# A change to a kernel

A Trainium2 kernel in Tile. Each change is traced through the code before it is run; then its result is given, and at the end why.

## The inputs

From the reference program:

~~~python
D_MODEL = 1024
BATCH = 1
SEQ = 256
DEPTH = 2
HEAD_DIM = 64
N_DIFF_HEADS = 4
DIFF_V_DIM = 2 * HEAD_DIM
DIFF_QK = N_DIFF_HEADS * 2 * HEAD_DIM
DIFF_WIDTH = N_DIFF_HEADS * DIFF_V_DIM
N_FOX_HEADS = 8
FOX_WIDTH = N_FOX_HEADS * HEAD_DIM
N_BUCKETS = 32
MAX_DISTANCE = 128
Q_BLOCK = 128
N_KEYS = 128
N_EXPERTS = N_KEYS * N_KEYS
PEER_HEADS = 8
PEER_TOPK = 16
PEER_QDIM = 256
PEER_HALF = PEER_QDIM // 2
TOKEN_BLOCK = 128
EPS = 1e-6
IN_SIZES = (DIFF_QK, DIFF_QK, DIFF_WIDTH, FOX_WIDTH, FOX_WIDTH, FOX_WIDTH, N_FOX_HEADS, D_MODEL, D_MODEL)
IN_WIDTH = sum(IN_SIZES)
CTX_LEN = 256
GRID_W = 64
N_MOD = 9
D_FF = 2816
FNET_GROUPS = 4
FNET_GROUP_DIM = 128
FNET_DIM = FNET_GROUPS * FNET_GROUP_DIM
NA_HEADS = 8
NA_HEAD_DIM = 64
NA_DIM = NA_HEADS * NA_HEAD_DIM
NA_KH = 8
NA_KW = 16
AB_IN_DIM = FNET_DIM + 3 * NA_DIM
AB_OUT_DIM = FNET_DIM + NA_DIM
MLA_HEADS = 8
MLA_NOPE = 128
MLA_ROPE = 64
MLA_V = 128
MLA_Q_RANK = 384
MLA_KV_RANK = 128
ROPE_BASE = 10000.0
def setup_inputs(seed=0):
    out = dict(first_inputs(seed))
    for name, value in second_inputs(seed + 1).items():
        if name != "x":
            out[name + "_2"] = value
    return out
def setup_inputs(seed=0):
    import zlib
    import numpy as np
    out = dict(_drawn_inputs(seed))
    spreads = {}
    factors = {'b_forget': 2.676,
     'diff_subln_g': 4.432,
     'norm2_g': 6.366,
     'final_norm_g': 2.815,
     'norm_g_2': 8.0,
     'ab_rpb_2': 8.0,
     'mla_g_q_2': 8.0,
     'mla_g_kv_2': 26.296,
     'final_g_2': 7.883}
    for name, (base, spread) in spreads.items():
        noise = np.random.default_rng([zlib.crc32(name.encode()), seed]).standard_normal(out[name].shape)
        drawn = base * np.exp(spread * noise) if base else spread * noise
        out[name] = __import__('jax').numpy.asarray(drawn.astype(out[name].dtype))
    for name, factor in factors.items():
        out[name] = (out[name] * factor).astype(out[name].dtype)
    return out
~~~

## The kernel

This version passes the check below. Parts that the changes do not touch are left out, as marked.

~~~python
import math
from contextlib import ExitStack
import concourse.bass as bass
import concourse.tile as tile
from concourse import mybir
F32 = mybir.dt.float32
F32R = mybir.dt.float32r
U32 = mybir.dt.uint32
AF = mybir.ActivationFunctionType
ALU = mybir.AluOpType
AX = mybir.AxisListType
NEG = -1.0e30
EPS = 1e-6
DEPTH = 2
DFF_CH = 22
ADA = dict(gate=5, norm2=0, na=9, ffn=3, mixe=3)
AHEAD, NAT, NAT0 = 17, 15, 10
SMB, SBB, PSM = 4, 4, (2, 1, 1)
MIXSPLIT = lambda nc, i: None
class Emit:
    def __init__(self, tc, ctx, a):
        self.tc, self.nc, self.ctx, self.a = tc, tc.nc, ctx, a
        nc = self.nc
        self.const = ctx.enter_context(tc.tile_pool(name="const", bufs=1))
        self.ring = ctx.enter_context(tc.tile_pool(name="ring", bufs=1))
        self.ps = ctx.enter_context(tc.tile_pool(name="psum", bufs=4, space=bass.MemoryType.PSUM))
        self.small = ctx.enter_context(tc.tile_pool(name="small", bufs=4))
    def sec(self, n):
        pass
    def phase_psum(self, es, name, **bufs):
        self.pp = es.enter_context(self.tc.tile_pool(name="ps_" + name, bufs=1, space=bass.MemoryType.PSUM,
                                                     reuse_waits="tile"))
        self.pbufs = bufs
    def psum(self, shape, tag):
        return self.pp.tile(shape, F32, tag=tag, name=tag, bufs=self.pbufs[tag])
    def psg(self, shape):
        return self.ps.tile(shape, F32, tag="A", name="A")
    def load(self, src, n):
        raw = self.ring.tile([128, 2048], F32, tag="raw", name="raw", bufs=3)
        self.nc.sync.dma_start(raw[:, :n], src)
        return raw
    def split(self, raw, n, eng=None):
        nc = self.nc
        hi = self.ring.tile([128, 2048], F32R, tag="hi", name="hi", bufs=2)
        lo = self.ring.tile([128, 2048], F32R, tag="lo", name="lo", bufs=2)
        for o in range(0, n, 1024):
            c = slice(o, min(n, o + 1024))
            nc.scalar.activation(hi[:, c], raw[:, c], AF.Copy)
            e = eng[o // 1024] if isinstance(eng, tuple) else eng or nc.vector
            e.tensor_tensor(lo[:, c], raw[:, c], hi[:, c].bitcast(F32), op=ALU.subtract)
        return hi, lo
    def weights(self, src, n, eng=None):
        return self.split(self.load(src, n), n, eng)
    def mm3(self, out, l, r, first, last):
        nc = self.nc
        nc.tensor.matmul(out, l[0], r[0], start=first, stop=False)
        nc.tensor.matmul(out, l[0], r[1], start=False, stop=False)
        nc.tensor.matmul(out, l[1], r[0], start=False, stop=last)
    def hilo(self, hi, lo, src):
        self.nc.scalar.activation(hi, src, AF.Copy)
        self.nc.vector.tensor_tensor(lo, src, hi.bitcast(F32), op=ALU.subtract)
    def rstd(self, ss, n, d):
        nc = self.nc
        m = self.small.tile([128, n], F32, tag="rm%d" % n, name="rm")
        nc.vector.tensor_scalar(m, ss, 1.0 / d, EPS, op0=ALU.mult, op1=ALU.add)
        r = self.small.tile([128, n], F32, tag="rr%d" % n, name="rr")
        nc.gpsimd.tensor_tensor(r, m, self.mhalf[:, :n], op=ALU.pow)
        return r
    def gbcast(self, pool, src, n, tag):
        t = pool.tile([128, n], F32, tag=tag, name=tag)
        self.nc.gpsimd.dma_start(t, src.partition_broadcast(128))
        return t
    def constants(self):
        nc, a, c = self.nc, self.a, self.const
        kp = c.tile([128, 364], F32, name="kpack")
# ... lines 76 to 83 left out
        self.iota = c.tile([128, 128], F32, name="iota")
        nc.gpsimd.iota(self.iota, pattern=[[1, 128]], base=0, channel_multiplier=0,
                       allow_small_or_imprecise_dtypes=True)
        self.ones = c.tile([128, 128], F32, name="ones")
        nc.vector.memset(self.ones, 1.0)
        self.mhalf = c.tile([128, 8], F32, name="mhalf")
        nc.vector.memset(self.mhalf, -0.5)
        self.mods = [c.tile([128, 72, 2], F32, name="mods%d" % l) for l in range(DEPTH)]
    def norm_tok(self, pool, X, g, hT, raw=None):
        nc = self.nc
        xg, dg = {}, []
        for tb in range(2):
            ss = []
            for b in range(2):
                c = slice(512 * b, 512 * b + 512)
                junk = pool.tile([128, 512], F32, tag="nsqj", name="nsqj", bufs=2)
                s_ = self.small.tile([128, 1], F32, tag="ss%d" % b, name="ss")
                nc.scalar.activation(junk, X[:, tb, c], AF.Square, accum_out=s_)
                ss.append(s_)
                xg[tb, b] = pool.tile([128, 512], F32, tag="njunk", name="xg", bufs=4)
                nc.vector.tensor_tensor(xg[tb, b], X[:, tb, c], g[:, c], op=ALU.mult)
            m0 = self.small.tile([128, 1], F32, tag="nm0", name="nm0")
            nc.vector.tensor_scalar(m0, ss[0], 1.0 / 1024, EPS, op0=ALU.mult, op1=ALU.add)
            m = self.small.tile([128, 1], F32, tag="nm1", name="nm1")
            nc.vector.tensor_scalar(m, ss[1], 1.0 / 1024, m0, op0=ALU.mult, op1=ALU.add)
            r = self.small.tile([128, 1], F32, tag="nr1", name="nr1")
            nc.gpsimd.tensor_tensor(r, m, self.mhalf[:, :1], op=ALU.pow)
            d = pool.tile([128, 128], F32, tag="ndiag", name="ndiag", bufs=2)
            nc.vector.tensor_scalar(d, self.ident, r, None, op0=ALU.mult)
            dg.append(d)
        for b in range(2):
            for tb in range(2):
                p = self.psg([128, 4, 128])
                for q in range(4):
                    nc.tensor.matmul(p[:, q, :], xg[tb, b][:, 128 * q:128 * q + 128], dg[tb], start=True, stop=True)
                sl = (slice(None), slice(4 * b, 4 * b + 4), slice(128 * tb, 128 * tb + 128))
                if hT is not None:
                    self.hilo(hT[0][sl], hT[1][sl], p)
                if raw is not None:
                    nc.vector.tensor_copy(raw[sl], p)
    def ada_setup(self):
        nc, a, c = self.nc, self.a, self.const
        self.ada_todo = [(l, nb) for l in range(DEPTH) for nb in range(18)]
        self.sc = c.tile([128, 8, 32], F32, name="adasc")
        nc.vector.memset(self.sc, 0.0)
        nc.scalar.activation(self.sc[:, :, 0:2], self.cv, AF.Silu)
    def ada(self, n):
        for _ in range(min(n, len(self.ada_todo))):
            self.ada_block(*self.ada_todo.pop(0))
    def ada_block(self, l, nb):
        nc, a = self.nc, self.a
        p = self.psg([128, 512])
        for kh in range(2):
            w = self.load(a["ada_w"][l, nb, kh], 2048)
            for cidx in range(4):
                nc.tensor.matmul(p[32 * cidx:32 * cidx + 32, :], self.sc[:, 4 * kh + cidx, :],
                                 w[:, 512 * cidx:512 * cidx + 512], start=kh == 0, stop=kh == 1,
                                 tile_position=(0, 32 * cidx))
        e = self.small.tile([128, 512], F32, tag="adae", name="adae", bufs=2)
        nc.scalar.activation(e, p, AF.Copy)
        p2 = self.psg([128, 4, 2])
        for q in range(4):
            nc.tensor.matmul(p2[:, q, :], e[:, 128 * q:128 * q + 128], self.adasel, start=True, stop=True)
        nc.vector.tensor_tensor(self.mods[l][:, 4 * nb:4 * nb + 4, :], p2,
                                self.adab[:, l, 4 * nb:4 * nb + 4].unsqueeze(2).to_broadcast([128, 4, 2]),
                                op=ALU.add)
    def softmax_rows(self, pool, ps, mask, nk, tag):
        nc = self.nc
        sb = pool.tile([128, 256], F32, tag=tag, name="sb", bufs=SBB)
        mx = pool.tile([128, 1], F32, tag="mx", name="mx", bufs=SMB)
        nc.vector.tensor_tensor_reduce(sb[:, :nk], ps, mask, 1.0, -3.0e38, ALU.add, ALU.max, mx)
        nm = pool.tile([128, 1], F32, tag="nm", name="nm", bufs=SMB)
        nc.vector.tensor_scalar(nm, mx, -1.0, None, op0=ALU.mult)
        s = pool.tile([128, 1], F32, tag="sm", name="sm", bufs=SMB)
        nc.scalar.activation(sb[:, :nk], sb[:, :nk], AF.Exp, bias=nm, accum_out=s)
        r = pool.tile([128, 1], F32, tag="sr", name="sr", bufs=SMB)
        nc.vector.reciprocal(r, s)
        return sb, r
    def mixer1(self, l, X):
        nc, a, tc = self.nc, self.a, self.tc
        lam_init = 0.8 - 0.6 * math.exp(-0.3 * l)
        with ExitStack() as es:
            P = es.enter_context(tc.tile_pool(name="mix%d" % l, bufs=1, reuse_waits="tile"))
            self.phase_psum(es, "mix%d" % l, S=PSM[0], T=PSM[1], Y=PSM[2])
            row = P.tile([128, 1424], F32, name="row")
            (nc.sync if l == 0 else nc.gpsimd).dma_start(row, a["mixrow"][l].partition_broadcast(128))
            g1, lam, subg, bfb = row[:, 0:1024], row[:, 1024:1280], row[:, 1280:1408], row[:, 1408:1424]
            pack = P.tile([128, 2560], F32, name="pack")
            nc.gpsimd.dma_start(pack, a["mixpack"][l])
            biasd = pack[:, 0:1536].rearrange("p (h k) -> p h k", h=4)
            maskf = pack[:, 1536:1920]
            tri = pack[:, 1920:2432].rearrange("p (b k) -> p b k", b=2)
            wffr = pack[:, 2432:2560].rearrange("p (k n) -> p k n", k=8)
            hT = (P.tile([128, 8, 256], F32R, name="hTh"), P.tile([128, 8, 256], F32R, name="hTl"))
            self.sec("m1norm")
            self.norm_tok(P, X, g1, hT)
            lp = P.tile([128, 2, 64], F32, name="lp")
            lv = lam.rearrange("p (a b d) -> p a b d", a=2, b=2)
            nc.vector.tensor_tensor(lp, lv[:, :, 0, :], lv[:, :, 1, :], op=ALU.mult)
            ls2 = P.tile([128, 2], F32, name="ls2")
            nc.vector.tensor_reduce(ls2, lp, axis=AX.X, op=ALU.add)
            nc.scalar.activation(ls2, ls2, AF.Exp)
            nlam = P.tile([128, 1], F32, name="nlam")
# ... lines 187 to 189 left out
            def fm_pair(i):
                w = self.weights(a["w_in_fm"][l, i], 2048, MIXSPLIT(nc, i))
                p = self.psg([128, 2, 256])
                for c in range(2):
                    for k in range(8):
                        o = (c * 8 + k) * 128
                        self.mm3(p[:, c, :], (w[0][:, o:o + 128], w[1][:, o:o + 128]),
                                 (hT[0][:, k, :], hT[1][:, k, :]), k == 0, k == 7)
                return p
            def tm_block(i):
                ps = [self.psg([128, 512]) for _ in range(2)]
                for kh in range(2):
                    w = self.weights(a["w_in_tm"][l, 2 * i + kh], 2048, MIXSPLIT(nc, 4 * i))
                    for tb in range(2):
                        for k4 in range(4):
                            k = 4 * kh + k4
                            ts = slice(128 * tb, 128 * tb + 128)
                            ws = slice(512 * k4, 512 * k4 + 512)
                            self.mm3(ps[tb], (hT[0][:, k, ts], hT[1][:, k, ts]), (w[0][:, ws], w[1][:, ws]),
                                     k == 0, k == 7)
                return ps
            qk = {}
            for nm in ("d", "f"):
                qT = P.tile([128, 4, 256], F32, name="qT" + nm)
                kP = P.tile([128, 4, 2, 256], F32, name="kP" + nm)
                nc.gpsimd.memset(kP[64:128, :, 0, :], 0.0)
                nc.gpsimd.memset(kP[0:64, :, 1, :], 0.0)
                qk[nm] = (qT, kP)
            vtok = {nm: P.tile([128, 2, 512], F32, name="v" + nm) for nm in ("d", "f")}
            self.sec("m1misc")
            def project(gi, nm):
# ... lines 221 to 225 left out
                for i in range(2):
                    p = fm_pair(4 * gi + 2 + i)
                    nc.vector.tensor_copy(kP[0:64, 2 * i:2 * i + 2, 0, :], p[0:64])
                    nc.vector.tensor_copy(kP[64:128, 2 * i:2 * i + 2, 1, :], p[64:128])
                ps = tm_block(gi)
                for tb in range(2):
                    nc.scalar.activation(vtok[nm][:, tb, :], ps[tb], AF.Copy)
            project(0, "d")
            wffh = P.tile([128, 8, 16], F32R, name="wffh")
            wffl = P.tile([128, 8, 16], F32R, name="wffl")
            self.hilo(wffh, wffl, wffr)
            pf = self.psum([128, 2, 16], "Y")
            for tb in range(2):
                for k in range(8):
                    ts = slice(128 * tb, 128 * tb + 128)
                    self.mm3(pf[:, tb, :], (hT[0][:, k, ts], hT[1][:, k, ts]),
                             (wffh[:, k, :], wffl[:, k, :]), k == 0, k == 7)
            sh = [128, 2, 16]
            z = P.tile(sh, F32, name="fz")
            nc.vector.tensor_tensor(z, pf, bfb.unsqueeze(1).to_broadcast(sh), op=ALU.add)
            az = P.tile(sh, F32, name="faz")
            nc.vector.scalar_tensor_tensor(az, z, -1.0, z, op0=ALU.mult, op1=ALU.max)
            ez = P.tile(sh, F32, name="fez")
            nc.scalar.activation(ez, az, AF.Exp, scale=-1.0)
            u1 = P.tile(sh, F32, name="fu1")
            nc.vector.tensor_scalar(u1, ez, 1.0, None, op0=ALU.add)
            d1 = P.tile(sh, F32, name="fd1")
            nc.vector.tensor_scalar(d1, u1, -1.0, None, op0=ALU.add)
            nc.vector.tensor_tensor(d1, ez, d1, op=ALU.subtract)
            ru = P.tile(sh, F32, name="fru")
            nc.vector.reciprocal(ru, u1)
            nc.vector.tensor_tensor(d1, d1, ru, op=ALU.mult)
            lu = P.tile(sh, F32, name="flu")
            nc.scalar.activation(lu, u1, AF.Ln)
            nc.vector.tensor_tensor(lu, lu, d1, op=ALU.add)
            lsg = P.tile([128, 2, 128], F32, name="flsg")
            nc.gpsimd.memset(lsg, 0.0)
            nc.vector.scalar_tensor_tensor(lsg[:, :, 0:16], z, 0.0, lu, op0=ALU.min, op1=ALU.subtract)
            pc = self.psum([128, 256], "Y")
            for tb in range(2):
                nc.tensor.matmul(pc, lsg[:, tb, :], tri[:, tb, :], start=tb == 0, stop=tb == 1)
            cT = P.tile([128, 256], F32, name="fcT")
            nc.scalar.activation(cT, pc, AF.Copy)
            yf = (P.tile([128, 4, 256], F32R, name="yfh"), P.tile([128, 4, 256], F32R, name="yfl"))
            yd = (P.tile([128, 4, 256], F32R, name="ydh"), P.tile([128, 4, 256], F32R, name="ydl"))
            self.sec("diff")
            qT, kP = qk["d"]
            for tb in range(2):
                nk = 128 * (tb + 1)
                ts = slice(128 * tb, 128 * tb + 128)
                po = self.psum([128, 4, 128], "Y")
                for h in range(4):
                    mk = biasd[:, h, 128 * tb:128 * tb + nk] if tb else biasd[:, h, 0:128]
                    p = self.psum([128, 2, 256], "S")
                    e = []
                    for m in range(2):
# ... lines 282 to 284 left out
                    nr = P.tile([128, 1], F32, tag="nr", name="nr", bufs=SMB)
# ... lines 286 to 288 left out
                    nc.vector.scalar_tensor_tensor(w[:, :nk], w[:, :nk], e[0][1], e[1][0][:, :nk],
                                                   op0=ALU.mult, op1=ALU.add)
                    pt = self.psum([128, 2, 128], "T")
                    for kb in range(tb + 1):
                        nc.tensor.transpose(pt[:, kb, :], w[:, 128 * kb:128 * kb + 128], self.ident)
                    wT = P.tile([128, 2, 128], F32, tag="wT", name="wT", bufs=4)
# ... lines 295 to 298 left out
                o = P.tile([128, 4, 128], F32, tag="njunk", name="do", bufs=4)
                nc.scalar.activation(o, po, AF.Copy)
                sq = P.tile([128, 4, 128], F32, tag="njunk", name="dsq", bufs=4)
                nc.vector.tensor_tensor(sq, o, o, op=ALU.mult)
                ss = self.small.tile([128, 4], F32, tag="ss4", name="ss4")
# ... lines 304 to 306 left out
                nc.vector.tensor_tensor(o, o, subg.unsqueeze(1).to_broadcast([128, 4, 128]), op=ALU.mult)
                pt = self.psum([128, 4, 128], "T")
                for h in range(4):
                    nc.tensor.transpose(pt[:, h, :], o[:, h, :], self.ident)
# ... lines 311 to 314 left out
            for tb in range(2):
                nk = 128 * (tb + 1)
                ts = slice(128 * tb, 128 * tb + 128)
                mk = maskf[:, 128 * tb:128 * tb + nk] if tb else maskf[:, 0:128]
                py = self.psum([128, 4, 128], "Y")
                for h in range(8):
                    p = self.psum([128, 256], "S")
                    dl = P.tile([128, 128], F32, tag="fdl", name="fdl", bufs=3)
                    nc.vector.tensor_scalar(dl, cT[:, ts], self.fsel[:, 0:1], self.fsel[:, 2 + h:3 + h],
                                            op0=ALU.mult, op1=ALU.add)
                    dr = P.tile([128, 256], F32, tag="fdr", name="fdr", bufs=3)
# ... lines 326 to 330 left out
                    nc.vector.tensor_scalar(sb[:, :nk], sb[:, :nk], r, None, op0=ALU.mult)
                    pt = self.psum([128, 2, 128], "T")
                    for kb in range(tb + 1):
                        nc.tensor.transpose(pt[:, kb, :], sb[:, 128 * kb:128 * kb + 128], self.ident)
                    wT = P.tile([128, 2, 128], F32, tag="wT", name="wT", bufs=4)
# ... lines 336 to 342 left out
            gab = P.tile([128, 16, 256], F32, name="gab")
            for i in range(8):
                p = fm_pair(8 + i)
                nc.vector.tensor_copy(gab[:, 2 * i:2 * i + 2, :], p)
                if i >= 8 - ADA["gate"]:
                    self.ada(1)
            for i in range(4):
                nc.scalar.activation(gab[:, 4 * i:4 * i + 4, :], gab[:, 4 * i:4 * i + 4, :], AF.Sigmoid)
            self.sec("do")
            mg = (P.tile([128, 8, 256], F32R, name="hTh"), P.tile([128, 8, 256], F32R, name="hTl"))
            td = P.tile([128, 8, 256], F32, name="kPd")
            for j, (nm, y) in enumerate((("w_do", yd), ("w_fo", yf))):
                for half in range(2):
                    w = self.weights(a[nm][l, half], 2048)
                    for q in range(0, 4, 2):
                        m = 4 * half + q
                        p = self.psg([128, 2, 256])
                        for z in range(2):
                            for k in range(4):
# ... lines 362 to 366 left out
                        else:
                            t = P.tile([128, 2, 256], F32, tag="mt", name="mt", bufs=2)
# ... lines 369 to 372 left out
            for dh in range(2):
                ps = [self.psg([128, 512]) for _ in range(2)]
                for kh in range(2):
                    w = self.weights(a["w_out"][l, 2 * dh + kh], 2048)
                    for tb in range(2):
                        ts = slice(128 * tb, 128 * tb + 128)
                        for k4 in range(4):
                            k = 4 * kh + k4
                            ws = slice(512 * k4, 512 * k4 + 512)
                            self.mm3(ps[tb], (mg[0][:, k, ts], mg[1][:, k, ts]), (w[0][:, ws], w[1][:, ws]),
                                     k == 0, k == 7)
                for tb in range(2):
                    xs = X[:, tb, 512 * dh:512 * dh + 512]
                    nc.vector.tensor_tensor(xs, ps[tb], xs, op=ALU.add)
    def peer(self, l, X, native_pairs, ahead):
        nc, a, tc = self.nc, self.a, self.tc
        with ExitStack() as es:
            P = es.enter_context(tc.tile_pool(name="peer%d" % l, bufs=1, reuse_waits="tile"))
            self.phase_psum(es, "peer%d" % l, S=1, T=1, U=2)
            hT = (P.tile([128, 8, 256], F32R, name="phTh"), P.tile([128, 8, 256], F32R, name="phTl"))
            idxT = P.tile([128, 3, 256], F32, name="idxT")
            def u_pair(pi):
                raw = self.load(a["expert_u"][l, pi], 2048)
                p = self.psum([128, 2, 256], "U")
                nat = pi < native_pairs
                if not nat:
                    w = self.split(raw, 2048)
                for c in range(2):
                    for k in range(8):
                        o = (c * 8 + k) * 128
                        if nat:
                            nc.tensor.matmul(p[:, c, :], raw[:, o:o + 128], hF[:, k, :], start=k == 0, stop=k == 7)
                        else:
                            self.mm3(p[:, c, :], (w[0][:, o:o + 128], w[1][:, o:o + 128]),
                                     (hT[0][:, k, :], hT[1][:, k, :]), k == 0, k == 7)
                act = P.tile([128, 2, 256], F32, tag="act", name="act", bufs=ahead)
                nc.scalar.activation(act, p, AF.Gelu)
                return act
            acts = {}
            hF = P.tile([128, 8, 256], F32, name="phF")
            with ExitStack() as es2:
                Q = es2.enter_context(tc.tile_pool(name="topk%d" % l, bufs=1, reuse_waits="tile"))
                g2 = self.gbcast(Q, a["norm2_g"][l], 1024, "g2")
                skT = Q.tile([128, 2, 128], F32, name="skT")
                nc.gpsimd.dma_start(skT, a["sub_keysT"][l])
                self.sec("norm2")
                self.norm_tok(Q, X, g2, hT)
                self.ada(ADA["norm2"])
                self.sec("query")
                S = [Q.tile([128, 16, 128], F32, name="S%d" % tb) for tb in range(2)]
                for i in range(8):
                    w = self.weights(a["w_query"][l, i], 2048, nc.gpsimd)
                    p = self.psg([128, 2, 256])
                    for c in range(2):
                        for k in range(8):
                            o = (c * 8 + k) * 128
                            self.mm3(p[:, c, :], (w[0][:, o:o + 128], w[1][:, o:o + 128]),
                                     (hT[0][:, k, :], hT[1][:, k, :]), k == 0, k == 7)
                    qT = Q.tile([128, 2, 256], F32, tag="qT", name="qT", bufs=2)
                    nc.scalar.activation(qT, p, AF.Copy)
                    p2 = self.psum([128, 2, 2, 128], "S")
                    for tb in range(2):
                        for c in range(2):
                            nc.tensor.matmul(p2[:, tb, c, :], qT[:, c, 128 * tb:128 * tb + 128], skT[:, c, :],
                                             start=True, stop=True)
                    for tb in range(2):
                        nc.scalar.activation(S[tb][:, 2 * i:2 * i + 2, :], p2[:, tb], AF.Copy)
                for b in range(2):
                    ks = slice(4 * b, 4 * b + 4)
                    nc.gpsimd.tensor_tensor(hF[:, ks, :], hT[0][:, ks, :].bitcast(F32), hT[1][:, ks, :].bitcast(F32),
                                            op=ALU.add)
                self.sec("nat0")
                for pi in range(NAT0):
                    acts[pi] = u_pair(pi)
                if l == DEPTH - 1:
                    while self.ada_todo and self.ada_todo[0][0] == 0:
                        self.ada(1)
                self.sec("topk")
                for tb in range(2):
                    V = Q.tile([128, 8, 2, 16], F32, tag="V", name="V", bufs=2)
                    I = Q.tile([128, 8, 2, 16], U32, tag="I", name="I", bufs=2)
                    for hp in range(16):
# ... lines 455 to 458 left out
                        s2 = Q.tile([128, 128], F32, tag="s2", name="s2", bufs=3)
# ... lines 460 to 462 left out
                    If = Q.tile([128, 8, 2, 16], F32, tag="If", name="If", bufs=2)
                    nc.vector.tensor_copy(If, I)
                    C = Q.tile([128, 8, 112], F32, tag="C", name="C", bufs=2)
                    for o, x0, nx, ny in ((0, 0, 4, 16), (64, 4, 12, 4)):
                        sh = [128, 8, nx, ny]
                        nc.vector.tensor_tensor(
                            C[:, :, o:o + nx * ny].rearrange("p h (x y) -> p h x y", x=nx),
                            V[:, :, 0, x0:x0 + nx].unsqueeze(3).to_broadcast(sh),
                            V[:, :, 1, 0:ny].unsqueeze(2).to_broadcast(sh), op=ALU.add)
                    B = Q.tile([128, 8, 16], F32, tag="B", name="B", bufs=2)
                    J = Q.tile([128, 8, 16], U32, tag="J", name="J", bufs=2)
                    for h in range(8):
                        nc.vector.max(B[:, h, 0:8], C[:, h, :])
                        nc.vector.max_index(J[:, h, 0:8], B[:, h, 0:8], C[:, h, :])
                        c2 = Q.tile([128, 112], F32, tag="c2", name="c2", bufs=3)
# ... lines 478 to 480 left out
                    ge = Q.tile([128, 8, 16], F32, tag="ge", name="ge", bufs=2)
                    nc.vector.tensor_tensor(ge, B, B[:, :, 0:1].to_broadcast([128, 8, 16]), op=ALU.subtract)
                    nc.scalar.activation(ge, ge, AF.Exp)
                    gs = self.small.tile([128, 8], F32, tag="gs", name="gs")
# ... lines 485 to 487 left out
                    sel = self.lookup(Q, J, If)
                    pt = self.psum([128, 3, 128], "T")
                    for z, t in enumerate((sel[0], sel[1], ge.rearrange("p h k -> p (h k)"))):
                        nc.tensor.transpose(pt[:, z, :], t, self.ident)
                    nc.scalar.activation(idxT[:, :, 128 * tb:128 * tb + 128], pt, AF.Copy)
            gpool = es.enter_context(tc.tile_pool(name="g%d" % l, bufs=1, reuse_waits="tile"))
            with ExitStack() as es2:
                Q = es2.enter_context(tc.tile_pool(name="gb%d" % l, bufs=1, reuse_waits="tile"))
                G = {}
                for gi in range(2):
                    G[gi] = gpool.tile([128, 32, 32, 8], F32, tag="G", name="G", bufs=2)
                self.sec("gbuild")
                for t0 in range(0, 256, 8):
                    st = Q.tile([128, 2, 32, 8], F32, tag="gst", name="gst", bufs=2)
                    tag = "lo" if (t0 // 8) % 2 else "hi"
                    oh = self.ring.tile([128, 2, 8, 128], F32, tag=tag, name="oh", bufs=2)
                    for hf in range(2):
                        sh = [128, 4, 128]
                        tt = t0 + 4 * hf
                        io = self.iota.unsqueeze(1).to_broadcast(sh)
                        oj, oi = oh[:, 0, 4 * hf:4 * hf + 4, :], oh[:, 1, 4 * hf:4 * hf + 4, :]
                        nc.vector.tensor_tensor(oj, io, idxT[:, 1, tt:tt + 4].unsqueeze(2).to_broadcast(sh),
                                                op=ALU.is_equal)
                        nc.vector.tensor_tensor(oi, io, idxT[:, 0, tt:tt + 4].unsqueeze(2).to_broadcast(sh),
                                                op=ALU.is_equal)
                        ng = 3 if hf else 2
                        sh2 = [128, ng, 128]
                        nc.gpsimd.tensor_tensor(oi[:, 0:ng, :], oi[:, 0:ng, :],
                                                idxT[:, 2, tt:tt + ng].unsqueeze(2).to_broadcast(sh2), op=ALU.mult)
                        for t in range(ng, 4):
                            nc.scalar.activation(oi[:, t, :], oi[:, t, :], AF.Copy, scale=idxT[:, 2, tt + t:tt + t + 1])
                        pg = self.psg([128, 4, 128])
                        for t in range(4):
                            nc.tensor.matmul(pg[:, t, :], oj[:, t, :], oi[:, t, :], start=True, stop=True)
# ... lines 522 to 529 left out
                self.sec("nat1")
                for pi in range(NAT0, native_pairs):
                    acts[pi] = u_pair(pi)
            self.sec("u2")
            for pi in range(native_pairs, min(ahead, 64)):
                acts[pi] = u_pair(pi)
            self.sec("pmain")
            acc = [[self.psg([128, 512]) for _ in range(2)] for _ in range(2)]
            R = es.enter_context(tc.tile_pool(name="pc%d" % l, bufs=2, reuse_waits="tile"))
            for pi in range(64):
                gi, go = divmod(2 * pi, 32)
                if gi >= 2 and go == 0:
                    gt = gpool.tile([128, 32, 32, 8], F32, tag="G", name="G", bufs=2)
                    nc.sync.dma_start(gt, self.gdram[l][gi - 2])
                    G[gi] = gt
                act = acts.pop(pi)
                av = act.rearrange("p c (g t) -> p c g t", t=8)
                nc.vector.tensor_tensor(av, av, G[gi][:, :, go:go + 2, :].rearrange("p g c t -> p c g t"), op=ALU.mult)
                ch = R.tile([128, 2, 256], F32R, tag="ch", name="ch")
                cl = R.tile([128, 2, 256], F32R, tag="cl", name="cl")
                self.hilo(ch, cl, act)
                w = self.weights(a["expert_v"][l, pi], 2048)
                for c in range(2):
                    for tb in range(2):
                        ts = slice(128 * tb, 128 * tb + 128)
                        for dh in range(2):
                            ws = slice(1024 * c + 512 * dh, 1024 * c + 512 * dh + 512)
                            self.mm3(acc[tb][dh], (ch[:, c, ts], cl[:, c, ts]), (w[0][:, ws], w[1][:, ws]),
                                     pi == 0 and c == 0, pi == 63 and c == 1)
                if pi + ahead < 64:
                    acts[pi + ahead] = u_pair(pi + ahead)
            for tb in range(2):
                for dh in range(2):
                    xs = X[:, tb, 512 * dh:512 * dh + 512]
                    nc.vector.tensor_tensor(xs, acc[tb][dh], xs, op=ALU.add)
    def lookup(self, Q, J, If):
        nc = self.nc
        Jv = J.rearrange("p h k -> p (h k)")
        D = Q.tile([128, 4, 128], U32, tag="D", name="D", bufs=2)
# ... lines 569 to 572 left out
        Df = Q.tile([128, 4, 128], F32, tag="Df", name="Df", bufs=2)
        nc.vector.tensor_copy(Df, D)
        nc.vector.tensor_scalar(Df[:, 2, :], Df[:, 2, :], 4.0, None, op0=ALU.add)
        Jf = Q.tile([128, 128], F32, tag="Jf", name="Jf", bufs=2)
        nc.vector.tensor_copy(Jf, Jv)
        nc.vector.tensor_scalar(Jf, Jf, 64.0, None, op0=ALU.is_ge)
        x = Q.tile([128, 2, 128], F32, tag="xy", name="xy", bufs=2)
# ... lines 580 to 582 left out
        sel = []
        sh = [128, 8, 16, 16]
        for z in range(2):
            eq = self.ring.tile(sh, F32, tag=("hi", "lo")[z], name="eq", bufs=2)
            nc.vector.tensor_tensor(eq.rearrange("p h k r -> p (h k) r"),
                                    x[:, z, :].unsqueeze(2).to_broadcast([128, 128, 16]),
                                    self.iota[:, 0:16].unsqueeze(1).to_broadcast([128, 128, 16]), op=ALU.is_equal)
            nc.gpsimd.tensor_tensor(eq, eq, If[:, :, z, :].unsqueeze(2).to_broadcast(sh), op=ALU.mult)
            t = Q.tile([128, 128], F32, tag="sel%d" % z, name="sel", bufs=2)
            nc.vector.tensor_reduce(t, eq.rearrange("p h k r -> p (h k) r"), axis=AX.X, op=ALU.add)
            sel.append(t)
        return sel
    def norm_fm(self, pool, XT, vs, gs, sh, hT):
        nc = self.nc
        for v in vs:
            cs = slice(256 * v, 256 * v + 256)
            for k in range(8):
                sq = self.np_.tile([128, 256], F32, tag="nsq", name="nsq", bufs=4)
# ... lines 601 to 603 left out
                else:
                    nacc = self.np_.tile([128, 256], F32, tag="nsq", name="nacc", bufs=4)
# ... lines 606 to 608 left out
            for k in range(8):
                xr = self.np_.tile([128, 256], F32, tag="nxr", name="nxr", bufs=2)
                nc.vector.tensor_tensor(xr, XT[:, k, cs], rb, op=ALU.mult)
                t = self.np_.tile([128, 256], F32, tag="nt", name="nt", bufs=3)
                nc.scalar.activation(t, xr, AF.Identity, scale=gs[:, k, v:v + 1], bias=sh[:, k, v:v + 1])
                self.hilo(hT[0][:, k, cs], hT[1][:, k, cs], t)
    def rstd_bcast(self, pool, sqs, d):
        nc = self.nc
        pss = self.psum([128, 2, 2], "T")
        n = len(sqs)
        for b in range(2):
# ... lines 620 to 622 left out
        r = self.rstd(pss[:, :, 0], 2, d)
        prb = self.psum([128, 256], "Y")
        for b in range(2):
            dg = self.np_.tile([128, 128], F32, tag="ndg", name="ndg", bufs=2)
# ... lines 627 to 629 left out
    def ffn(self, l, f, XT, hT, n):
        nc, a, tc = self.nc, self.a, self.tc
        with ExitStack() as es:
            P = es.enter_context(tc.tile_pool(name="ffn%d%d" % (l, f), bufs=1, reuse_waits="tile"))
            self.phase_psum(es, "ffn%d%d" % (l, f), D=2, T=1, Y=1)
            vs = (0, 1) if n == 512 else (0,)
            md = self.mods[l]
            i0 = 6 * f
            while self.ada_todo and self.ada_todo[0][0] <= l:
                self.ada(1)
            gs, sh, gt = self.mod_cols(P, l, i0, 2 * f, 0.5)
            self.norm_fm(P, XT, vs, gs, sh, hT)
            self.ada(ADA["ffn"])
            for half in range(2):
                ah = P.tile([128, 11, n], F32R, tag="ah", name="ah")
                al = P.tile([128, 11, n], F32R, tag="al", name="al")
                for j in range(11):
                    w = self.weights(a["ffn_gu"][l, f, 11 * half + j], 2048)
                    pp = [self.psg([128, n]) for _ in range(2)]
                    for z in range(2):
                        for k in range(8):
# ... lines 651 to 653 left out
                    s = P.tile([128, n], F32, tag="fs", name="fs", bufs=2)
                    nc.scalar.activation(s, pp[0], AF.Silu)
                    t = P.tile([128, n], F32, tag="ft", name="ft", bufs=2)
                    nc.vector.tensor_tensor(t, pp[1], s, op=ALU.mult)
                    self.hilo(ah[:, j, :], al[:, j, :], t)
                for m in range(8):
                    w = self.weights(a["ffn_dn"][l, f, half, m], 11 * 128)
                    p = self.psum([128, n], "D")
                    for j in range(11):
                        self.mm3(p, (w[0][:, 128 * j:128 * j + 128], w[1][:, 128 * j:128 * j + 128]),
                                 (ah[:, j, :], al[:, j, :]), j == 0, j == 10)
                    self.residual(XT, m, p, gt, vs)
    def residual(self, XT, m, p, gt, vs):
        for v in vs:
            cs = slice(256 * v, 256 * v + 256)
            self.nc.vector.scalar_tensor_tensor(XT[:, m, cs], p[:, cs], gt[:, m, v:v + 1], XT[:, m, cs],
                                                op0=ALU.mult, op1=ALU.add)
    def mod_cols(self, P, l, i0, gi, gscale):
        nc = self.nc
        md = self.mods[l]
        sh = md[:, 8 * i0:8 * i0 + 8, :]
        gs = self.np_.tile([128, 8, 2], F32, tag="gs", name="gs", bufs=2)
        nc.vector.scalar_tensor_tensor(gs, md[:, 8 * (i0 + 1):8 * (i0 + 2), :], 1.0,
# ... lines 677 to 679 left out
        if gscale != 1.0:
            g2 = self.np_.tile([128, 8, 2], F32, tag="gt", name="gt", bufs=2)
            nc.vector.tensor_scalar(g2, gt, gscale, None, op0=ALU.mult)
            gt = g2
        return gs, sh, gt
    def fm_chunk(self, p, w, c, K, hT, n, cstride=None):
        for k in range(K):
            o = (c * K + k) * 128
            self.mm3(p, (w[0][:, o:o + 128], w[1][:, o:o + 128]), (hT[0][:, k, :n], hT[1][:, k, :n]),
                     k == 0, k == K - 1)
    def attn_probs(self, P, p, nk, scale, bias=None):
        nc = self.nc
        sb = P.tile([128, 512], F32, tag="pe", name="pe", bufs=3)
        mx = P.tile([128, 1], F32, tag="mx", name="mx", bufs=SMB)
        nm = P.tile([128, 1], F32, tag="nm", name="nm", bufs=SMB)
        s = P.tile([128, 1], F32, tag="sm", name="sm", bufs=SMB)
# ... lines 696 to 699 left out
        else:
            m0 = P.tile([128, 1], F32, tag="m0", name="m0")
# ... lines 702 to 704 left out
            s2 = P.tile([128, 1], F32, tag="sm2", name="sm2")
# ... lines 706 to 708 left out
        r = P.tile([128, 1], F32, tag="sr", name="sr", bufs=SMB)
# ... lines 710 to 712 left out
    def probs_T(self, PT, sb, nkb, qb):
        nc = self.nc
        pt = self.psum([128, 4, 128], "T")
        for kb in range(nkb):
            nc.tensor.transpose(pt[:, kb, :], sb[:, 128 * kb:128 * kb + 128], self.ident)
        nc.scalar.activation(PT[:, :nkb, 128 * qb:128 * qb + 128], pt[:, :nkb, :], AF.Copy)
    def mixer_even(self, l, XT, hT):
        nc, a, tc = self.nc, self.a, self.tc
        with ExitStack() as es:
            P = es.enter_context(tc.tile_pool(name="mixe", bufs=1, reuse_waits="tile"))
            self.phase_psum(es, "mixe", S=2, T=1, Y=1)
            gs, sh, gt = self.mod_cols(P, l, 3, 1, 1.0)
            self.norm_fm(P, XT, (0, 1), gs, sh, hT)
            self.ada(ADA["mixe"])
            dft = P.tile([128, 1280], F32, name="dft")
            nc.gpsimd.dma_start(dft, a["k_dft"])
            dftd = dft[:, 0:256]
            dftn = dft[:, 256:1280].rearrange("p (z b n) -> p z b n", z=2, b=2)
            uT = P.tile([128, 4, 512], F32, name="uT")
            qT = P.tile([128, 4, 512], F32, name="nqT")
            kP = P.tile([128, 4, 2, 512], F32, name="nkP")
            nc.gpsimd.memset(kP[64:128, :, 0, :], 0.0)
            nc.gpsimd.memset(kP[0:64, :, 1, :], 0.0)
            v = P.tile([128, 4, 512], F32, name="nv")
            for i in range(6):
                w = self.weights(a["ab_in_fm"][i], 2048)
                for c in range(2):
                    p = self.psg([128, 512])
                    self.fm_chunk(p, w, c, 8, hT, 512)
                    j = (2 * i + c) % 4
                    if i < 2:
                        nc.scalar.activation(uT[:, j, :], p, AF.Copy)
                    elif i < 4:
                        nc.scalar.activation(qT[:, j, :], p, AF.Copy, scale=0.125)
                    else:
                        nc.vector.tensor_copy(kP[0:64, j, 0, :], p[0:64])
                        nc.vector.tensor_copy(kP[64:128, j, 1, :], p[64:128])
            pv = [self.psg([128, 512]) for _ in range(4)]
            for kh in range(2):
                w = self.weights(a["ab_in_v"][kh], 2048)
                for tb in range(4):
                    ts = slice(128 * tb, 128 * tb + 128)
# ... lines 755 to 762 left out
            for g in range(4):
                rt = P.tile([128, 4, 256], F32, tag="rt", name="rt", bufs=2)
                for nb in range(4):
                    p = self.psg([128, 256])
                    nc.tensor.matmul(p, uT[:, g, 128 * nb:128 * nb + 128], dftd, start=True, stop=True)
                    nc.vector.tensor_copy(rt[:, nb, :], p)
                p = self.psg([128, 2, 256])
                for s_ in range(2):
                    for j in range(4):
                        nb, z = divmod(j, 2)
                        nc.tensor.matmul(p[:, s_, :], rt[:, 2 * s_ + nb, 128 * z:128 * z + 128], dftn[:, z, nb, :],
                                         start=j == 0, stop=j == 3)
                yy = p.rearrange("p s n -> p (s n)")
                self.hilo(y[0][:, g, :], y[1][:, g, :], yy)
            self.ada(ADA["na"])
            for c in range(4):
                bias = P.tile([128, 2, 2, 256], F32, tag="nab", name="nab", bufs=2)
# ... lines 780 to 782 left out
                for hh in range(2):
                    h = 2 * c + hh
                    o = 64 * hh
                    PT = P.tile([128, 4, 256], F32, tag="PT", name="PT", bufs=2)
# ... lines 787 to 794 left out
                    PT = P.tile([128, 4, 256], F32, tag="PT", name="PT", bufs=2)
# ... lines 796 to 813 left out
    def rms_split(self, P, ch, nch, n, g, d, dst):
        nc = self.nc
        for b in range(n // 256):
            cs = slice(256 * b, 256 * b + 256)
            sqs = []
            for k in range(nch):
                sq = self.np_.tile([128, 256], F32, tag="nsq", name="nsq", bufs=4)
# ... lines 821 to 823 left out
            for k in range(nch):
                t = self.np_.tile([128, 256], F32, tag="nt", name="nt", bufs=3)
                nc.vector.scalar_tensor_tensor(t, ch[:, k, cs], g[:, k:k + 1], rb, op0=ALU.mult, op1=ALU.mult)
                self.hilo(dst[0][:, k, cs], dst[1][:, k, cs], t)
    def mixer_odd(self, l, XT, hT):
        nc, a, tc = self.nc, self.a, self.tc
        scale = 192.0 ** -0.5
        with ExitStack() as es:
            P = es.enter_context(tc.tile_pool(name="mixo", bufs=1, reuse_waits="tile"))
# ... lines 833 to 835 left out
            mp = P.tile([128, 644], F32, name="mlapack")
# ... lines 837 to 840 left out
            zq = P.tile([128, 3, 256], F32, name="zq")
            zkv = P.tile([128, 1, 512], F32, name="zkv")
            zr = P.tile([128, 512], F32, name="zr")
# ... lines 844 to 852 left out
            cq = (P.tile([128, 3, 256], F32R, name="cqh"), P.tile([128, 3, 256], F32R, name="cql"))
            ckv = (P.tile([128, 1, 512], F32R, name="ckvh"), P.tile([128, 1, 512], F32R, name="ckvl"))
            self.rms_split(P, zkv, 1, 512, gq[:, 3:4], 128, ckv)
            self.rms_split(P, zq, 3, 256, gq[:, 0:3], 384, cq)
            kr = P.tile([128, 2, 512], F32, name="krP")
            nc.gpsimd.memset(kr[64:128, 0, :], 0.0)
            nc.gpsimd.memset(kr[0:64, 1, :], 0.0)
            def rot(dst, src):
                p = self.psum([128, 256], "S")
                nc.tensor.matmul(p, perm, src, start=True, stop=True)
                t = self.np_.tile([128, 256], F32, tag="nsq", name="rott", bufs=4)
                nc.vector.tensor_tensor(t, p, rope[:, 1, :], op=ALU.mult)
                nc.vector.tensor_tensor(dst, src, rope[:, 0, :], op=ALU.mult)
                nc.vector.tensor_tensor(dst, dst, t, op=ALU.add)
            zl = P.tile([128, 256], F32, name="zl")
# ... lines 868 to 872 left out
            kn = P.tile([128, 8, 512], F32, name="kn")
            v = P.tile([128, 4, 1024], F32, name="mv")
            qn = P.tile([128, 8, 256], F32, name="qn")
            qr = P.tile([128, 4, 256], F32, name="qr")
# ... lines 877 to 889 left out
            for i in range(3):
                w = self.weights(a["mla_uq"][i], 1536)
                for c in range(4):
# ... lines 893 to 897 left out
                    else:
                        t = self.np_.tile([128, 256], F32, tag="nt", name="qrr", bufs=3)
# ... lines 900 to 902 left out
            for h in range(8):
                PT = P.tile([128, 4, 256], F32, tag="PT", name="PT", bufs=2)
# ... lines 905 to 921 left out
    def run(self):
        nc, a, tc, ctx = self.nc, self.a, self.tc, self.ctx
        dpool = ctx.enter_context(tc.tile_pool(name="gdram", bufs=1, space=bass.MemoryType.DRAM))
        self.gdram = [dpool.tile([2, 128, 32, 32, 8], F32, name="gd%d" % l) for l in range(DEPTH)]
        with ExitStack() as es:
            P = es.enter_context(tc.tile_pool(name="x", bufs=1))
            X = P.tile([128, 2, 1024], F32, name="X")
# ... lines 929 to 935 left out
            xt_pool = ctx.enter_context(tc.tile_pool(name="xt", bufs=1, side="right"))
            XT = xt_pool.tile([128, 8, 512], F32, name="XT")
            nc.gpsimd.dma_start(XT[:, :, 256:512], a["ctxT"])
            with ExitStack() as es2:
                N = es2.enter_context(tc.tile_pool(name="fin1", bufs=1, reuse_waits="tile"))
                fg = self.gbcast(N, a["final_norm_g"], 1024, "fg")
                self.norm_tok(N, X, fg, None, XT)
        H = ctx.enter_context(tc.tile_pool(name="h2", bufs=1))
        self.np_ = ctx.enter_context(tc.tile_pool(name="n2", bufs=1))
        def hbuf():
            return (H.tile([128, 8, 512], F32R, tag="h2h", name="h2h"), H.tile([128, 8, 512], F32R, tag="h2l", name="h2l"))
# ... lines 947 to 950 left out
        with ExitStack() as es:
            P = es.enter_context(tc.tile_pool(name="fin2", bufs=1, reuse_waits="tile"))
# ... lines 953 to 955 left out
            for k in range(8):
                sq = self.np_.tile([128, 256], F32, tag="nsq", name="nsq", bufs=4)
# ... lines 958 to 960 left out
                else:
                    nacc = self.np_.tile([128, 256], F32, tag="nsq", name="nacc", bufs=4)
# ... lines 963 to 965 left out
            o = P.tile([128, 8, 256], F32, name="o")
# ... lines 967 to 970 left out
def prep(inp):
    import numpy as np
    f = np.float32
    A = {}
    g = {k: np.asarray(v) for k, v in inp.items()}
    def fm(w):
        K, M = w.shape[0] // 128, w.shape[1] // 128
        t = w.reshape(K, 128, M // 2, 2, 128).transpose(2, 1, 3, 0, 4)
        return np.ascontiguousarray(t).reshape(M // 2, 128, 2 * K * 128)
    def tm(w):
        n = w.shape[1] // 512
        t = w.reshape(2, 4, 128, n, 512).transpose(3, 0, 2, 1, 4)
        return np.ascontiguousarray(t).reshape(2 * n, 128, 2048)
# ... lines 984 to 997 left out
        A[n] = g[n]
# ... lines 999 to 1056 left out
    nb = np.where(ok[None], g["ab_rpb_2"][0][:, ri, ci], f(NEG)).astype(f)
# ... lines 1058 to 1091 left out
def fm4(np, w):
    t = w.reshape(4, 128, 2, 4, 128).transpose(2, 1, 3, 0, 4)
    return np.ascontiguousarray(t).reshape(2, 128, 2048)
def kernel(**inputs):
# ... lines 1096 to 1100 left out
    a = {k[3:]: nc.dram_tensor(k, v.shape, mybir.dt.from_np(v.dtype), kind="ExternalInput").ap()
         for k, v in arrays.items()}
    a["out"] = nc.dram_tensor("out", (1024, 256), F32, kind="ExternalOutput").ap()
# ... lines 1104 to 1108 left out
~~~

## The check

Each version is built for the chip and then run in the instruction-level simulator with its race detector on. The run must end, and the outputs must be finite and agree with the reference within bounds. A version can fail by a data race, a semaphore race, a deadlock, NaN or inf, wrong values, a read of memory that it has not written, or a refusal by the build. The simulator fills memory that was never written with NaN and refuses most reads of bytes that still belong to an earlier tile. Tile gives a tile its slot at its first write; tiles of one tag take their slots in the order in which the code first writes them, while other ready work may be reordered; a deadlock over slots is found when the kernel is built.

## Change 1, to the kernel above

~~~diff
--- before.py
+++ after.py
@@ -13,9 +13,10 @@
 EPS = 1e-6
 DEPTH = 2
 DFF_CH = 22
-ADA = dict(gate=5, norm2=0, na=9, ffn=3, mixe=3)
+ADA = dict(main=5, gate=3, norm2=0, na=9, ffn=3, mixe=3)
 AHEAD, NAT, NAT0 = 17, 15, 10
 SMB, SBB, PSM = 4, 4, (2, 1, 1)
+QSPLIT = lambda nc, i: nc.gpsimd if i >= 2 else None
 MIXSPLIT = lambda nc, i: None
 class Emit:
     def __init__(self, tc, ctx, a):
@@ -127,12 +128,12 @@
         self.sc = c.tile([128, 8, 32], F32, name="adasc")
         nc.vector.memset(self.sc, 0.0)
         nc.scalar.activation(self.sc[:, :, 0:2], self.cv, AF.Silu)
-    def ada(self, n):
+    def ada(self, n, ps=None):
         for _ in range(min(n, len(self.ada_todo))):
-            self.ada_block(*self.ada_todo.pop(0))
-    def ada_block(self, l, nb):
+            self.ada_block(*self.ada_todo.pop(0), ps or (self.psg, self.psg))
+    def ada_block(self, l, nb, ps):
         nc, a = self.nc, self.a
-        p = self.psg([128, 512])
+        p = ps[0]([128, 512])
         for kh in range(2):
             w = self.load(a["ada_w"][l, nb, kh], 2048)
             for cidx in range(4):
@@ -141,7 +142,7 @@
                                  tile_position=(0, 32 * cidx))
         e = self.small.tile([128, 512], F32, tag="adae", name="adae", bufs=2)
         nc.scalar.activation(e, p, AF.Copy)
-        p2 = self.psg([128, 4, 2])
+        p2 = ps[1]([128, 4, 2])
         for q in range(4):
             nc.tensor.matmul(p2[:, q, :], e[:, 128 * q:128 * q + 128], self.adasel, start=True, stop=True)
         nc.vector.tensor_tensor(self.mods[l][:, 4 * nb:4 * nb + 4, :], p2,
@@ -421,7 +422,7 @@
                 self.sec("query")
                 S = [Q.tile([128, 16, 128], F32, name="S%d" % tb) for tb in range(2)]
                 for i in range(8):
-                    w = self.weights(a["w_query"][l, i], 2048, nc.gpsimd)
+                    w = self.weights(a["w_query"][l, i], 2048, QSPLIT(nc, i))
                     p = self.psg([128, 2, 256])
                     for c in range(2):
                         for k in range(8):
@@ -556,6 +557,8 @@
                             ws = slice(1024 * c + 512 * dh, 1024 * c + 512 * dh + 512)
                             self.mm3(acc[tb][dh], (ch[:, c, ts], cl[:, c, ts]), (w[0][:, ws], w[1][:, ws]),
                                      pi == 0 and c == 0, pi == 63 and c == 1)
+                if pi % ADA["main"] == ADA["main"] - 1 and l < DEPTH - 1:
+                    self.ada(1, (lambda sh: self.psum(sh, "S"), lambda sh: self.psum(sh, "T")))
                 if pi + ahead < 64:
                     acts[pi + ahead] = u_pair(pi + ahead)
             for tb in range(2):
~~~

### Trace

1. Hunks in order.
 - Constants: `ADA` gains `main=5`, `gate` goes from 5 to 3. `QSPLIT` is a new module-level lambda.
 - `ada` gains `ps=None` and passes `ps or (self.psg, self.psg)`. `ada_block` takes `ps`; its `p` comes from `ps[0]([128, 512])` and its `p2` from `ps[1]([128, 4, 2])`.
 - Query loop in `peer`: the split engine becomes `QSPLIT(nc, i)` instead of `nc.gpsimd`. Tags `hi`, `lo`.
 - `pmain` loop: for `l < DEPTH - 1`, every fifth `pi` runs one ada block with PSUM tags `S` and `T`. It touches `raw`, `adae`, `mods`.

2. Names and call forms. `ada(1)` and `ada(ADA["norm2"])` without `ps` give `(self.psg, self.psg)`. `psg(self, shape)` takes one argument, and so do the lambdas. The lambdas' parameter `sh` is local, so no outer name is captured wrongly; `self.psum` resolves `self.pp` at call time. The only printed caller of `ada_block` is `ada`, and it passes `l, nb, ps`. Each name binds.

3. Split engine. In `split`, `e = eng[o // 1024] if isinstance(eng, tuple) else eng or nc.vector`. For i=0 and 1, `QSPLIT` gives None, so `nc.vector`; for i=2 to 7 it gives `nc.gpsimd`. The operation is `tensor_tensor(lo, raw, hi.bitcast(F32), subtract)` with all operands in SBUF, legal on both engines. The Vector form is already what `weights(src, n)` uses for `expert_v`. Both inputs start at partition 0, so the quadrant hang on the Vector engine does not arise. The consumers read `w` as before, and Tile orders them on whichever engine wrote `lo`.

4. Which PSUM pool is live in `pmain`? `peer` opens `phase_psum(es, "peer%d" % l, S=1, T=1, U=2)` on `es`, and the printed body calls no other `phase_psum` before the loop ends. `pbufs["S"]` and `pbufs["T"]` therefore exist, one slot each. Banks: the `psum` pool's tag A has 4, S 1, T 1, U 2, total 8, the limit, and no new tag is added. `[128, 512]` F32 is 2048 bytes, one whole bank; earlier `S` tiles `[128, 2, 2, 128]` are also 512 words. `p2` with 8 words fits T, whose slot held `[128, 3, 128]`.

5. Does the block deadlock on PSUM? `acc` is four `psg` tiles, all of tag A, held from pi=0 to the residual add after pi=63. An ada block on `psg` would never get a slot there. The added call supplies `S` and `T`, so no tag-A tile is asked for inside the loop. The last holder of S before the loop is `p2` of query i=7, whose readers are the copies into `S[tb]`; the last of T is `pt` of topk tb=1, read by the copy into `idxT`. Both finish ahead of anything in `pmain` that needs them. That question closes.

6. Loop by hand, l=0. pi=0..3: no ada. pi=4: `4 % 5 == 4`, block 1. After `expert_v` pair 4 is loaded and split, `ada_block` takes `raw` twice, writes S with 8 matmuls, copies S to `e`, writes T with 4 matmuls, and adds T into `mods`. Then `u_pair(21)` takes `raw` and U.
 Middle trip pi=34: block 7. S was last read by block 6's `nc.scalar.activation(e, p, AF.Copy)`, and T by its `tensor_tensor` into `mods`; neither reader waits on block 7. pi=59: block 12, while `59 + 17 < 64` is false, so no `u_pair`. pi=63: `63 % 5 == 3`, none.
 For l=1 the condition `l < DEPTH - 1` is 1 < 1, false.

7. Ring slots in code order. `raw` has 3 slots. At pi=4 the sequence is v4, ada kh0, ada kh1, u21. u21 takes the slot of v4, freed by the split's activation and subtract, which need only `hi` and `lo`. Those wait on matmuls into `acc` of earlier pairs. v5 takes the slot of kh0, freed by its four S matmuls, which wait only on the load and S. `adae` has 2 slots, freed by the matmuls into `p2`.
 Could ready work reorder into a cycle? S needs only raw; `e` needs only S and an old `adae`; T needs only `e`; `mods` is a constant-pool tile. No tile in the chain waits for a later tile of `raw`, `hi`, `lo`, U or `act`. The `act` slot of `u_pair(21)` is that of act 4, last read by `hilo(ch, cl, act)`, ahead of the ada call. No cycle.

8. Accumulation bits. The `acc` groups stay open over 64 pairs while the ada matmuls use `start=kh == 0`. The Trainium skill's PSUM page says a first matmul clears bits in its 2 KiB bank and written quadrants only. S and T are banks other than the four of `acc`, so no partial sum is lost. Within S the four column tiles write quadrants 0-31, 32-63, 64-95 and 96-127, each with its own start at kh=0 and addition at kh=1. All 128 partitions of S are written (`sc` gives 32 columns per `cidx`) before `e` reads it. In T, q=0..3 start and finish separate columns one after another, and no group remains open.

9. PSUM collisions and legality. Scalar reads S and Vector reads T; the PE may meanwhile write `acc` and U, which are other banks. Same-bank pairs within S or T have Tile's dependences. The Vector `tensor_tensor` has one PSUM input, `p2`, and one SBUF input, `adab`, which is within the rule that a Vector instruction may have at most one PSUM tensor input.

10. Are all blocks still produced before use? `ada_todo` holds 36. With l=0, gate: `i >= 8 - 3`, i=5,6,7, 3 blocks. `pmain` 12, total 15. With l=1, gate 3 more, total 18, finishing layer 0. At `while self.ada_todo and self.ada_todo[0][0] == 0` the head is layer 1, so zero trips. Before: 5 + 5 + 8 = 18. The second half starts from the same list, and `ffn` still drains with `ada_todo[0][0] <= l`. The order of calls in `run` is partly left out, but popping is sequential, so each block is done once under its own `(l, nb)`.

11. Is anything read before it is written? `self.sc`, `self.adasel`, `self.adab` and `a["ada_w"]` are the sources that mixer1's gate blocks use earlier; `sc` is cleared and filled in `ada_setup`. `mods[0]` blocks 3 to 14 are now written in `pmain` of l=0. Its printed readers, such as `mod_cols`, belong to the later part, and Tile tracks the write before the read. No new SBUF tile exists, so space does not grow.

12. Pool end. The last S and T users come at pi=59 of l=0; the next phase pool over these banks is opened with `reuse_waits="tile"`, and its new tiles wait for the old ones' accessors, here the copy into `e` and the add into `mods`. The values are the same arithmetic in another order of issue.

13. Weighing. No failing place was found. The riskiest new access is the ada block's PSUM tile while `acc` occupies all of tag A; the line `self.ada(1, (lambda sh: self.psum(sh, "S"), lambda sh: self.psum(sh, "T")))` closes it, with S and T idle since topk. Second is the count of blocks, closed by 3 + 12 + 3 = 18. The forecast is that the version should pass.

Verdict before the run: it passes the check (chance of passing: 93 in 100).

### Result

The version passed the check.

## Why change 1 passed

A near version deadlocked:

~~~text
DeadlockException: Deadlock detected!
Tile G_9614 (needed by I-9615, InstDMACopy from kernel.py::544) is waiting for a slot of tag 'G' (without tag= or offset=, a tile's tag is its name) of pool 'g0' (bufs=2); all of that tag's slots are held by G_3735, G_8072.
Tile A_5412 (needed by I-5415, InstMatmult from kernel.py::140) is waiting for a slot of tag 'A' (without tag= or offset=, a tile's tag is its name) of pool 'psum' (bufs=4); all of that tag's slots are held by A_4888, A_4889, A_4890, A_4891.
[cut]
~~~

From that version to this one:

~~~diff
--- before.py
+++ after.py
@@ -14,5 +14,5 @@
 DEPTH = 2
 DFF_CH = 22
-ADA = dict(main=6, gate=5, norm2=1, na=9, ffn=3, mixe=3)
+ADA = dict(main=5, gate=3, norm2=0, na=9, ffn=3, mixe=3)
 AHEAD, NAT, NAT0 = 17, 15, 10
 SMB, SBB, PSM = 4, 4, (2, 1, 1)
@@ -129,10 +129,10 @@
         nc.vector.memset(self.sc, 0.0)
         nc.scalar.activation(self.sc[:, :, 0:2], self.cv, AF.Silu)
-    def ada(self, n):
+    def ada(self, n, ps=None):
         for _ in range(min(n, len(self.ada_todo))):
-            self.ada_block(*self.ada_todo.pop(0))
-    def ada_block(self, l, nb):
+            self.ada_block(*self.ada_todo.pop(0), ps or (self.psg, self.psg))
+    def ada_block(self, l, nb, ps):
         nc, a = self.nc, self.a
-        p = self.psg([128, 512])
+        p = ps[0]([128, 512])
         for kh in range(2):
             w = self.load(a["ada_w"][l, nb, kh], 2048)
@@ -143,5 +143,5 @@
         e = self.small.tile([128, 512], F32, tag="adae", name="adae", bufs=2)
         nc.scalar.activation(e, p, AF.Copy)
-        p2 = self.psg([128, 4, 2])
+        p2 = ps[1]([128, 4, 2])
         for q in range(4):
             nc.tensor.matmul(p2[:, q, :], e[:, 128 * q:128 * q + 128], self.adasel, start=True, stop=True)
@@ -559,5 +559,5 @@
                                      pi == 0 and c == 0, pi == 63 and c == 1)
                 if pi % ADA["main"] == ADA["main"] - 1 and l < DEPTH - 1:
-                    self.ada(1)
+                    self.ada(1, (lambda sh: self.psum(sh, "S"), lambda sh: self.psum(sh, "T")))
                 if pi + ahead < 64:
                     acts[pi + ahead] = u_pair(pi + ahead)
~~~

The change puts an ada block inside the `pmain` loop, where `acc = [[self.psg([128, 512]) for _ in range(2)] for _ in range(2)]` holds all four slots of the `psum` pool's tag `A` from the first pair to the residual add after pair 63. A block that asked `psg` for its tile there would wait for a slot that only the end of the loop frees, while the `raw` tiles of such waiting blocks fill the 3 slots that the loop's later loads need.

The line that keeps it right is `self.ada(1, (lambda sh: self.psum(sh, "S"), lambda sh: self.psum(sh, "T")))`, with `ps[0]` and `ps[1]` in `ada_block`. `S` and `T` belong to the phase pool, one slot each, and their last users before the loop are the query and topk copies.

The near version called plain `self.ada(1)`. Its message shows the result: `A_5412`, needed by a matmul of `ada_block`, waits for tag `A`, whose slots are held by `A_4888` to `A_4891`, four tiles as in `acc`. The wait of `G_9614` on tag `G` is likely a consequence, since the pairs that read the held `G` tiles stand behind the block. The deciding rule, that a tile waits until a slot of its tag is free, is shown by the message; the counts come from the code.

The trace in hindsight. The forecast was right, and step 5 decided it: four `acc` tiles fill tag `A`, and the block takes `S` and `T` instead. Recounted: banks 4+1+1+2 = 8; main blocks at pi=4, 9, ..., 59 are 12; layer 0 gets 3+12+3 = 18; the earlier 5+5+8 = 18 also holds.



Steps 10 and 11 rest partly on left-out lines of `run` and `mod_cols`. The result settles for the checker the doubts about slot order in `raw` and `adae`, the reuse of `S` and `T`, and the readiness of `mods`. On a chip this version was not run.

To carry over. When work that takes a PSUM tile is moved into a loop, count the slots of its tag that accumulators hold across the whole loop; if they hold all of them, check that the moved work draws on other tags whose slots are free there.
